# A change to a kernel

A Trainium2 kernel in Tile for eight cores. Each change is traced through the code before it is run; then its result is given, and at the end why.

## The inputs

From the reference program:

~~~python
D_MODEL = 1024
BATCH = 1
SEQ = 512
DEPTH = 2
N_META = 16
CHUNK = 64
SUB = 16
RET_HEADS = 4
RET_DK = 128
RET_DV = 128
GLA_HEADS = 4
GLA_DK = 64
GLA_DV = 128
GLA_GATE_RANK = 16
GLA_TAU = 16.0
D_FF = 2816
CONV_W = 3
ROPE_BASE = 10000.0
EPS = 1e-6
RET_QK = RET_HEADS * RET_DK
RET_V = RET_HEADS * RET_DV
GLA_QK = GLA_HEADS * GLA_DK
GLA_V = GLA_HEADS * GLA_DV
D_MIX = RET_V + GLA_V
IN_SPLITS = (RET_QK, RET_QK, RET_V, RET_V, GLA_QK, GLA_QK, GLA_V, GLA_V, GLA_GATE_RANK)
IN_WIDTH = 2 * RET_QK + 2 * RET_V + 2 * GLA_QK + 2 * GLA_V + GLA_GATE_RANK
kernel_name = "hybrid_retention_gla_convffn"
_drawn_inputs = setup_float32
def setup_float32(seed: int = 0) -> dict:
    key = jax.random.key(0)
    ks = jax.random.split(key, 18)
    nrm = lambda k, shape, s: jax.random.normal(k, shape, jnp.float32) * s
    gain = lambda k, shape: 1.0 + 0.02 * jax.random.normal(k, shape, jnp.float32)
    return {
        "x": nrm(ks[0], (BATCH, SEQ, D_MODEL), 1.0),
        "meta_tokens": nrm(ks[1], (N_META, D_MODEL), 1.0),
        "pre_mix_norm": gain(ks[2], (DEPTH, D_MODEL)),
        "w_in": nrm(ks[3], (DEPTH, D_MODEL, IN_WIDTH), D_MODEL ** -0.5),
        "gla_gate_w2": nrm(ks[4], (DEPTH, GLA_GATE_RANK, GLA_QK), GLA_GATE_RANK ** -0.5),
        "gla_gate_b": nrm(ks[5], (DEPTH, GLA_QK), 0.1),
        "ret_norm_w": gain(ks[6], (DEPTH, RET_V)),
        "gla_norm_w": gain(ks[7], (DEPTH, GLA_V)),
        "w_out": nrm(ks[8], (DEPTH, D_MIX, D_MODEL), D_MIX ** -0.5),
        "post_mix_norm": gain(ks[9], (DEPTH, D_MODEL)),
        "pre_ffn_norm": gain(ks[10], (DEPTH, D_MODEL)),
        "ffn_up": nrm(ks[11], (DEPTH, D_MODEL, 2 * D_FF), D_MODEL ** -0.5),
        "ffn_conv_w": nrm(ks[12], (DEPTH, CONV_W, 2 * D_FF), CONV_W ** -0.5),
        "ffn_conv_b": nrm(ks[13], (DEPTH, 2 * D_FF), 0.02),
        "ffn_down": nrm(ks[14], (DEPTH, D_FF, D_MODEL), D_FF ** -0.5),
        "post_ffn_norm": gain(ks[15], (DEPTH, D_MODEL)),
    }
def setup_float32(seed=0):
    import zlib
    import numpy as np
    out = dict(_drawn_inputs(seed))
    spreads = {}
    factors = {'ret_norm_w': 2.885, 'gla_norm_w': 3.08, 'post_ffn_norm': 2.822}
    for name, (base, spread) in spreads.items():
        noise = np.random.default_rng([zlib.crc32(name.encode()), seed]).standard_normal(out[name].shape)
        drawn = base * np.exp(spread * noise) if base else spread * noise
        out[name] = __import__('jax').numpy.asarray(drawn.astype(out[name].dtype))
    for name, factor in factors.items():
        out[name] = (out[name] * factor).astype(out[name].dtype)
    return out
def setup_inputs():
    return {k: jnp.asarray(v).astype(jnp.bfloat16) for k, v in setup_float32(0).items()}
~~~

## The kernel

This version passes the check below.

~~~python
import numpy as np
import ml_dtypes
from concourse import mybir
import concourse.bass as bass
BF = mybir.dt.bfloat16
F32 = mybir.dt.float32
ACT = mybir.ActivationFunctionType
ALU = mybir.AluOpType
GROUPS = [list(range(8))]
D = 1024
L = 528
DFF = 2816
FT = [128, 128, 96]
EPS = 1e-6
def input_shard_spec():
    return {}
def _tables():
    bf = ml_dtypes.bfloat16
    ident = np.eye(128, dtype=np.float32)
    perm = np.zeros((128, 128), np.float32)
    for m in range(128):
        perm[(m + 64) % 128, m] = 1.0
    mask = np.zeros((128, 64), np.float32)
    for p in range(128):
        mask[p, (p % 64):] = 1.0
    j = np.arange(64)[:, None]
    cols = []
    for t in range(64):
        cols.append((j <= t).astype(np.float32) - (j <= 16 * (t // 16) + 7))
    for a in range(4):
        for t in range(16 * (a + 1)):
            cols.append((j <= 16 * a + 7).astype(np.float32) - (j <= t))
    for t in range(64):
        cols.append((j <= 63).astype(np.float32) - (j <= t))
    for t in range(64):
        cols.append((j <= t).astype(np.float32))
    mx = np.concatenate(cols, axis=1)
    mx = np.concatenate([mx, mx], axis=0)
    jm = np.arange(128)[:, None]
    cols = [(jm <= t).astype(np.float32) - (jm <= 7) for t in range(16)]
    cols += [(jm <= 7).astype(np.float32) - (jm <= t) for t in range(16)]
    cols += [(jm <= 15).astype(np.float32) - (jm <= t) for t in range(16)]
    mm = np.concatenate(cols, axis=1)
    mm[16:] = 0.0
    sel = np.concatenate([(jm < 64).astype(np.float32), (jm >= 64).astype(np.float32)], axis=1)
    common = np.concatenate([ident, perm, mask, mx, mm, sel], axis=1).astype(bf)
    half = 64
    inv = (10000.0 ** (-np.arange(half, dtype=np.float32) / half)).astype(np.float32)
    ang = np.arange(L, dtype=np.float32)[None, :] * inv[:, None]
    c, s = np.cos(ang), np.sin(ang)
    rope = np.zeros((8, 128, 2 * L), np.float32)
    scal = np.zeros((8, 128, 4), np.float32)
    zb = np.zeros((8, 2, 128), np.float32)
    for core in range(8):
        if core < 4:
            rope[core, :64, :L] = c
            rope[core, 64:, :L] = c
            rope[core, :64, L:] = -s
            rope[core, 64:, L:] = s
            scal[core, :, 0] = 128.0 ** -0.5
            scal[core, :, 1] = 1.0
            g = 1.0 - 2.0 ** (-5.0 - core)
            g16 = g ** 16
            z0 = np.log(g16 / (1.0 - g16))
            hi = np.float32(np.float32(z0).astype(bf))
            zb[core, 0, :] = hi
            zb[core, 1, :] = z0 - hi
        else:
            rope[core, :, :L] = 1.0
            scal[core, :64, 0] = 64.0 ** -0.5
            scal[core, :, 2] = 1.0
        scal[core, :, 3] = float(core == 0)
    return common, rope.astype(bf), scal, zb.astype(bf)
def kernel(tc, ins, outs):
    nc = tc.nc
    out = outs[0]
    common, rope, scal, zb = _tables()
    t_common = nc.inline_tensor(common, name="t_common")
    t_rope = nc.inline_tensor(rope, name="t_rope")
    t_scal = nc.inline_tensor(scal, name="t_scal")
    t_zb = nc.inline_tensor(zb, name="t_zb")
    pid = nc.partition_id()
    f = pid // 4
    h = pid - f * 4
    q_off = nc.s_assert_within(pid * 128 + f * 1792 - f * pid * 64, 0, 2304, skip_runtime_bounds_check_because="pid in range(8)")
    k_off = nc.s_assert_within(pid * 128 + 512 + f * 1536 - f * pid * 64, 0, 2560, skip_runtime_bounds_check_because="pid in range(8)")
    v_off = nc.s_assert_within(pid * 128 + 1024 + f * 1024, 0, 2944, skip_runtime_bounds_check_because="pid in range(8)")
    g_off = nc.s_assert_within(pid * 128 + 1536 + f * 1024, 0, 3456, skip_runtime_bounds_check_because="pid in range(8)")
    h64 = nc.s_assert_within(h * 64, 0, 192, skip_runtime_bounds_check_because="pid in range(8)")
    h128 = nc.s_assert_within(h * 128, 0, 384, skip_runtime_bounds_check_because="pid in range(8)")
    f_off = nc.s_assert_within(pid * 352, 0, 2464, skip_runtime_bounds_check_because="pid in range(8)")
    x_off = nc.s_assert_within(pid * 66, 0, 462, skip_runtime_bounds_check_because="pid in range(8)")
    a_off = nc.s_assert_within(pid * 66 + ((8 - pid) // 8) * 16 - 16, 0, 446, skip_runtime_bounds_check_because="pid in range(8)")
    p1 = nc.s_assert_within(pid, 0, 7, skip_runtime_bounds_check_because="pid in range(8)")
    import contextlib
    with contextlib.ExitStack() as es:
        cp = es.enter_context(tc.sbuf_pool(name="const", bufs=1))
        wp = es.enter_context(tc.sbuf_pool(name="wts", bufs=2))
        rp = es.enter_context(tc.sbuf_pool(name="row", bufs=1))
        mp = es.enter_context(tc.sbuf_pool(name="mix", bufs=1))
        sp = es.enter_context(tc.sbuf_pool(name="small", bufs=1))
        ap = es.enter_context(tc.sbuf_pool(name="xch", bufs=1))
        def dep(a, b, cls):
            tc.add_manual_dep(a.ins, b.ins.name, mybir.DependencyInfo(cls, mybir.DependencyReason.DATA), reason="order")
        NOSYNC, SYNC = mybir.DependencyClass.NoSync, mybir.DependencyClass.Sync
        tab = {"cur": None, "acts": []}
        def preload(name):
            p = nc.scalar.preload_act_table_set(name)
            for a in tab["acts"]:
                dep(p, a, NOSYNC)
            tab["cur"], tab["acts"] = p, []
        def act(*a, **kw):
            r = nc.scalar.activation(*a, **kw)
            if tab["cur"] is not None:
                dep(r, tab["cur"], NOSYNC)
            tab["acts"].append(r)
            return r
        xb = cp.tile([50, D], BF, name="xb")
        nc.sync.dma_start(xb[:], ins["x"][0, bass.ds(x_off, 50), :])
        xa = cp.tile([16, D], BF, name="xa")
        nc.sync.dma_start(xa[:], ins["x"][0, bass.ds(a_off, 16), :])
        com = cp.tile([128, 722], BF, name="com")
        nc.scalar.dma_start(com[:, 0:128], t_common[:, 0:128])
        mt = cp.tile([16, D], BF, name="mt")
        nc.scalar.dma_start(mt[:], ins["meta_tokens"][:, :])
        sc = cp.tile([128, 4], F32, name="scal")
        nc.scalar.dma_start(sc[:], t_scal[bass.ds(p1, 1), :, :].rearrange("o p c -> (o p) c"))
        preload("natural_log_exp_and_others")
        ident, perm, mask = com[:, 0:128], com[:, 128:256], com[:, 256:320]
        mx, mm, sel = com[:, 320:672], com[:, 672:720], com[:, 720:722]
        vrow = cp.tile([64, 128], BF, name="vrow")
        for i, nm in enumerate(("pre_mix_norm", "post_mix_norm", "pre_ffn_norm", "post_ffn_norm")):
            nc.gpsimd.dma_start(vrow[16 * i:16 * i + 16, :], ins[nm][:, :].rearrange("l (k p) -> (l k) p", p=128))
        crow = cp.tile([52, 128], BF, name="crow")
        nc.vector.memset(crow[:], 0.0)
        w2l = cp.tile([34, 2, 128], BF, name="w2l")
        nc.vector.memset(w2l[:], 0.0)
        zbt = cp.tile([34, 128], BF, name="zbt")
        nc.vector.memset(zbt[:], 0.0)
        nc.gpsimd.dma_start(w2l[0:16, :, 0:64], ins["gla_gate_w2"][:, :, bass.ds(h64, 64)].rearrange("l r c -> r l c"))
        nc.gpsimd.dma_start(w2l[32:33, :, 0:64], ins["gla_gate_b"][:, bass.ds(h64, 64)].unsqueeze(0))
        nc.gpsimd.dma_start(zbt[32:34, :], t_zb[bass.ds(p1, 1), :, :].rearrange("o p c -> (o p) c"))
        rp_t = cp.tile([128, 2 * L], BF, name="rope")
        wtiles = [{}, {}]
        def gated(ins_, gate):
            if gate is not None:
                dep(ins_, gate, SYNC)
        def load_wi(l, gate=None, gate2=None, mid=None):
            wi = wp.tile([128, 8, 528], BF, name="wi")
            win = ins["w_in"]
            gated(nc.sync.dma_start(wi[:, :, 512:528], win[l, :, 3584:3600].rearrange("(k p) c -> p k c", p=128)), gate)
            wtiles[l]["wi"] = wi
            def part(j, off, g):
                gated(nc.sync.dma_start(wi[:, :, 128 * j:128 * j + 128],
                                        win[l, :, bass.ds(off, 128)].rearrange("(k p) c -> p k c", p=128)), g)
            part(0, q_off, gate)
            part(1, k_off, gate)
            rest = lambda g: (part(2, v_off, g), part(3, g_off, g))
            if mid is None:
                rest(gate)
            return rest
        def load_wo(l, gate=None):
            wo = wp.tile([128, 8, D], BF, name="wo")
            for j in range(4):
                gated(nc.sync.dma_start(wo[:, 2 * j:2 * j + 2, :],
                                        ins["w_out"][l, 256 * j:256 * j + 256, :].rearrange("(k p) c -> p k c", p=128)), gate)
            wtiles[l]["wo"] = wo
        def load_ffn(l, gate=None):
            up = wp.tile([128, 8, 704], BF, name="up")
            for a in range(2):
                for kh_ in range(2):
                    gated(nc.sync.dma_start(up[:, 4 * kh_:4 * kh_ + 4, 352 * a:352 * a + 352],
                                            ins["ffn_up"][l, 512 * kh_:512 * kh_ + 512, bass.ds(f_off + a * DFF, 352)]
                                            .rearrange("(k p) c -> p k c", p=128)), gate)
            dn = wp.tile([128, 3, D], BF, name="dn")
            dsrc = ins["ffn_down"]
            gated(nc.sync.dma_start(dn[:, 0:2, :], dsrc[l, bass.ds(f_off, 256), :].rearrange("(i p) c -> p i c", p=128)), gate)
            gated(nc.sync.dma_start(dn[0:96, 2, :], dsrc[l, bass.ds(f_off + 256, 96), :]), gate)
            wtiles[l]["up"], wtiles[l]["dn"] = up, dn
        wi_rest = load_wi(0, mid=True)
        def load_conv(gate):
            cw = ins["ffn_conv_w"][:, :, :].rearrange("l w (a f) -> l a w f", a=2)
            cbs = ins["ffn_conv_b"][:, :].rearrange("l (a f) -> l a f", a=2)
            for l in range(2):
                for a in range(2):
                    r = 6 * (2 * l + a)
                    gated(nc.sync.dma_start(crow[r:r + 6, :], cw[l, a, :, bass.ds(f_off, 256)].rearrange("w (i p) -> w i p", p=128)), gate)
                    r = 24 + 3 * (2 * l + a)
                    gated(nc.sync.dma_start(crow[r:r + 3, 0:96], cw[l, a, :, bass.ds(f_off + 256, 96)]), gate)
            for l in range(2):
                gated(nc.sync.dma_start(crow[36 + 4 * l:40 + 4 * l, :], cbs[l, :, bass.ds(f_off, 256)].rearrange("a (i p) -> a i p", p=128)), gate)
                gated(nc.sync.dma_start(crow[44 + 2 * l:46 + 2 * l, 0:96], cbs[l, :, bass.ds(f_off + 256, 96)]), gate)
            gated(nc.sync.dma_start(crow[48:50, :], ins["ret_norm_w"][:, bass.ds(h128, 128)]), gate)
            gated(nc.sync.dma_start(crow[50:52, :], ins["gla_norm_w"][:, bass.ds(h128, 128)]), gate)
        ones = cp.tile([128, 128], BF, name="ones")
        nc.vector.memset(ones[:], 1.0)
        zer = cp.tile([128, 320], BF, name="zer")
        nc.vector.memset(zer[:], 0.0)
        epst = cp.tile([128, 1], F32, name="epst")
        nc.vector.memset(epst[:], EPS)
        A2 = cp.tile([128, 4, 128], BF, name="A2")
        nc.vector.memset(A2[:], 0.0)
        hT = rp.tile([128, 8, 66], F32, name="hT")
        hbf = rp.tile([128, 8, 66], BF, name="hbf")
        hw = rp.tile([128, 8, 66], BF, name="hw")
        nv = cp.tile([128, 64], BF, name="nv")
        cv = cp.tile([128, 52], F32, name="cv")
        hw_ = cp.tile([128, 2], F32, name="hnw")
        fid = cp.tile([16, 32], BF, name="fid")
        nc.vector.tensor_scalar_mul(fid[:, 0:16], ident[0:16, 0:16], sc[0:16, 3:4])
        nc.vector.tensor_sub(fid[:, 16:32], ident[0:16, 0:16], fid[:, 0:16])
        with tc.psum_pool(name="ps0", bufs=1) as pp:
            xT = pp.tile([128, 8, 128], F32, name="xT")
            for k in range(8):
                ks = slice(128 * k, 128 * k + 128)
                nc.tensor.matmul(xT[:, k, 16:66], xb[:, ks], ident[0:50, 0:50], start=True, stop=True)
            for k in range(8):
                ks = slice(128 * k, 128 * k + 128)
                nc.tensor.matmul(xT[:, k, 0:16], mt[:, ks], fid[:, 0:16], start=True, stop=False)
                nc.tensor.matmul(xT[:, k, 0:16], xa[:, ks], fid[:, 16:32], start=False, stop=True)
            nc.vector.tensor_copy(hT[:], xT[:, :, 0:66])
            vT = pp.tile([128, 64], BF, name="vT")
            nc.tensor.transpose(vT[:], vrow[:], ident[0:64, 0:64])
            nc.vector.tensor_copy(nv[:], vT[:])
        def late_setup():
            with tc.psum_pool(name="ps1", bufs=1) as pp:
                cT = pp.tile([128, 52], BF, name="cT")
                nc.tensor.transpose(cT[:], crow[:], ident[0:52, 0:52])
                nc.vector.tensor_copy(cv[:], cT[:])
            hd = sp.tile([128, 2], F32, name="hd")
            nc.vector.tensor_sub(hd[:], cv[:, 48:50], cv[:, 50:52])
            nc.vector.scalar_tensor_tensor(hw_[:], hd[:], sc[:, 1:2], cv[:, 50:52], ALU.mult, ALU.add)
        def prep(l):
            w2 = cp.tile([34, 128], BF, name=f"w2_{l}")
            nc.vector.scalar_tensor_tensor(w2[:], w2l[:, l, :], sc[0:34, 2:3], zbt[:], ALU.mult, ALU.add)
            wtiles[l]["w2"] = w2
            wi = wtiles[l]["wi"]
            wz = wp.tile([128, 8, 128], BF, name="wz")
            wgs = mp.tile([16, 8, 128], BF, name="wgs")
            with tc.psum_pool(name=f"pz{l}", bufs=1) as pp:
                wg = pp.tile([16, 8, 128], BF, name="wg")
                for k in range(8):
                    nc.tensor.transpose(wg[:, k, :], wi[:, k, 512:528], ident)
                nc.vector.tensor_copy(wgs[:], wg[:])
                wzp = pp.tile([128, 8, 128], F32, name="wzp")
                for k in range(8):
                    nc.tensor.matmul(wzp[:, k, :], wgs[:, k, :], w2[0:16, :], start=True, stop=True)
                nc.vector.tensor_copy(wz[:], wzp[:])
            wtiles[l]["wz"] = wz
        def centre(l):
            wi = wtiles[l]["wi"]
            rs = sp.tile([128, 8], F32, name="rs")
            nc.vector.reduce_sum(rs[:], wi[:, :, 256:384], axis=mybir.AxisListType.X)
            rs2 = sp.tile([128, 8], F32, name="rs2")
            nc.vector.tensor_scalar(rs2[:], rs[:], sc[:, 1:2], 1.0 / 128.0, ALU.mult, ALU.mult)
            nc.vector.tensor_sub(wi[:, :, 256:384], wi[:, :, 256:384], rs2[:].unsqueeze(2).to_broadcast([128, 8, 128]))
        def conv_col(l, a, w, i):
            if w < 3:
                c = 6 * (2 * l + a) + 2 * w + i if i < 2 else 24 + 3 * (2 * l + a) + w
            else:
                c = 36 + 4 * l + 2 * a + i if i < 2 else 44 + 2 * l + a
            return cv[0:FT[i], c:c + 1]
        def bk(ap66):
            return ap66.unsqueeze(1).to_broadcast([128, 8, 66])
        def bw(col8):
            return col8.unsqueeze(2).to_broadcast([128, 8, 66])
        hss = {}
        last = {}
        def colsum(pp, tag, t):
            ms = pp.tile([128, 66], F32, name=tag)
            for k in range(8):
                last["pe"] = nc.tensor.matmul(ms[:], ones[:], t[:, k, :], start=(k == 0), stop=(k == 7))
            return ms
        def rsq(src, tag, dt_, more=()):
            ln = sp.tile([128, 66], F32, name="ln" + tag)
            act(ln[:], src, ACT.Ln, bias=epst[:], scale=1.0 / D)
            res = []
            for i, d in enumerate((dt_,) + tuple(more)):
                r = sp.tile([128, 66], d, name=f"r{tag}{i}")
                act(r[:], ln[:], ACT.Exp, scale=-0.5)
                res.append(r)
            return res
        def warm(pp, n):
            t = pp.tile([128, 512], F32, name="warm", tag="warm")
            for i in range(n):
                mmi = nc.tensor.matmul(t[:], com[:, 0:128], com[:, 0:512], start=True, stop=True)
                dep(mmi, last["pe"], NOSYNC)
                last["pe"] = mmi
        def send(hw2, r):
            hn = sp.tile([128, 8, 66], BF, name="hn")
            evs = [ap.tile([128, 4, 8, 66], BF, name=f"ev{j}") for j in range(2)]
            for j in range(2):
                last["hn"] = nc.vector.tensor_mul(hn[:, 4 * j:4 * j + 4], hw2[:, 4 * j:4 * j + 4],
                                                  r[:].unsqueeze(1).to_broadcast([128, 4, 66]))
            with tc.collective(replica_groups=GROUPS, shared_outs=[e[:] for e in evs], sems=2) as cc:
                incs = []
                for j in range(2):
                    incs.append(cc.remote_dma_broadcast_einops(
                        evs[j][:], hn[:, 4 * j:4 * j + 4], remote_sem=cc.sems[j], repeat="R p k f -> S p k R f"))
                for j in range(2):
                    cc.wait_inc(cc.sems[j], incs[j], acquire=[evs[j][:]])
            return evs
        def residual(pp, y, w1, w2):
            sq = sp.tile([128, 8, 66], BF, name="sq")
            nc.scalar.activation(sq[:], y, ACT.Square)
            yw = sp.tile([128, 8, 66], BF, name="yw")
            nc.vector.tensor_mul(yw[:], y, bw(w1))
            m1 = colsum(pp, "ms1", sq)
            if w2 is None:
                (r1,) = rsq(m1[:], "a", F32)
                t = sp.tile([128, 8, 66], F32, name="yt")
                for j in range(2):
                    k4 = slice(4 * j, 4 * j + 4)
                    nc.vector.tensor_mul(t[:, k4], yw[:, k4], r1[:].unsqueeze(1).to_broadcast([128, 4, 66]))
                    nc.vector.tensor_add(hbf[:, k4], hT[:, k4], t[:, k4])
                return None
            r1, r1b = rsq(m1[:], "a", F32, (BF,))
            yq = sp.tile([128, 8, 66], BF, name="yq")
            nc.gpsimd.tensor_mul(yq[:], yw[:], yw[:])
            hy = sp.tile([128, 8, 66], BF, name="hy")
            nc.vector.tensor_mul(hy[:], hbf[:], yw[:])
            m2 = colsum(pp, "ms2", hy)
            yww = sp.tile([128, 8, 66], BF, name="yww")
            nc.vector.tensor_mul(yww[:], yw[:], bw(w2))
            m3 = colsum(pp, "ms3", yq)
            a1 = sp.tile([128, 66], F32, name="a1")
            nc.vector.scalar_tensor_tensor(a1[:], m2[:], 2.0, r1[:], ALU.mult, ALU.mult)
            c1 = sp.tile([128, 66], F32, name="cc1")
            nc.vector.tensor_add(c1[:], a1[:], hss["t"][:])
            t2 = sp.tile([128, 8, 66], BF, name="t2r")
            nc.vector.tensor_mul(t2[:], yww[:], bk(r1b[:]))
            hw2 = sp.tile([128, 8, 66], BF, name="hw2")
            b0 = sp.tile([128, 66], F32, name="b0")
            nc.vector.tensor_mul(b0[:], m3[:], r1[:])
            b1 = sp.tile([128, 66], F32, name="b1")
            nc.vector.tensor_mul(b1[:], b0[:], r1[:])
            s = sp.tile([128, 66], F32, name="hss", tag="hssB" if hss.get("i") else "hssA")
            hss["i"] = not hss.get("i")
            nc.vector.tensor_add(s[:], b1[:], c1[:])
            nc.vector.tensor_add(hw2[:], hw[:], t2[:])
            hss["t"] = s
            (r2,) = rsq(s[:], "b", BF)
            warm(pp, 12)
            evs = send(hw2, r2)
            t = sp.tile([128, 8, 66], F32, name="yt")
            nc.vector.tensor_mul(t[:], yw[:], bk(r1[:]))
            nc.vector.tensor_add(hT[:], hT[:], t[:])
            return evs
        def next_w(w):
            nc.gpsimd.tensor_copy(hbf[:], hT[:])
            nc.gpsimd.tensor_mul(hw[:], hT[:], bw(w))
        def first_norm(pp):
            w = nv[:, 0:8]
            sq = sp.tile([128, 8, 66], BF, name="sq")
            nc.scalar.activation(sq[:], hT[:], ACT.Square)
            nc.vector.tensor_mul(hw[:], hT[:], bw(w))
            m = colsum(pp, "ms1", sq)
            s = sp.tile([128, 66], F32, name="hss", tag="hssB")
            nc.vector.tensor_copy(s[:], m[:])
            hss["t"] = s
            (r,) = rsq(m[:], "b", BF)
            return send(hw, r)
        def evk(evs, k):
            return evs[k // 4][:, k % 4].rearrange("p r f -> p (r f)")
        H = ((0, 272), (272, 528))
        def mixer(l, evs):
            W = wtiles[l]
            wi, w2, wo, wz = W["wi"], W["w2"], W["wo"], W["wz"]
            mrg = mp.tile([128, 8, 66], BF, name="mrg")
            mrf = mrg[:].rearrange("p a b -> p (a b)")
            with tc.psum_pool(name=f"pm{l}", bufs=8) as pp:
                def bank(name, shape, dt_=F32):
                    return pp.tile(shape, dt_, name=name, tag="b")
                def tk(c0, n):
                    return slice(16 + 64 * c0, 16 + 64 * (c0 + n))
                def pj(ts, col, k0, k1):
                    for t, (a, b) in zip(ts, H):
                        for k in range(k0, k1):
                            nc.tensor.matmul(t[:, 0:b - a], wi[:, k, col:col + 128], evk(evs, k)[:, a:b], start=(k == 0), stop=(k == 7))
                def two(name):
                    return [bank(f"{name}{i}", [128, 512]) for i in range(2)]
                zps = [bank("zA", [128, 3, 128]), bank("zB", [128, 2, 128])]
                slots = [(0, 0), (0, 1), (0, 2), (1, 0), (1, 1)]
                def zmm(k0, k1):
                    for s_, (t, i) in enumerate(slots):
                        a = 16 + 128 * (s_ - 1) if s_ else 0
                        for k in range(k0, k1):
                            nc.tensor.matmul(zps[t][:, i, :], evk(evs, k)[:, a:a + 128], wz[:, k, :], start=(k == 0), stop=False)
                        if k1 == 8:
                            nc.tensor.matmul(zps[t][:, i, :], ones[32:34, :], w2[32:34, :], start=False, stop=True)
                q = two("q")
                for s_, (t, i) in enumerate(slots):
                    a = 16 + 128 * (s_ - 1) if s_ else 0
                    for k in range(8):
                        nc.tensor.matmul(zps[t][:, i, :], evk(evs, k)[:, a:a + 128], wz[:, k, :], start=(k == 0), stop=False)
                    nc.tensor.matmul(zps[t][:, i, :], ones[32:34, :], w2[32:34, :], start=False, stop=True)
                az = mp.tile([128, 5, 128], F32, name="az")
                tz = mp.tile([128, 5, 128], F32, name="tz")
                la = mp.tile([128, 5, 128], F32, name="la")
                lhi = mp.tile([128, 5, 128], BF, name="lhi")
                llo = mp.tile([128, 5, 128], BF, name="llo")
                for zp, ss in zip(zps, (slice(0, 3), slice(3, 5))):
                    nc.scalar.activation(az[:, ss], zp[:], ACT.Abs)
                    nc.vector.tensor_scalar(tz[:, ss], zp[:], 0.0, -144.0, ALU.min, ALU.max)
                    act(az[:, ss], az[:, ss], ACT.Exp, scale=-1.0)
                    act(az[:, ss], az[:, ss], ACT.Ln, bias=1.0)
                    nc.vector.tensor_sub(lhi[:, ss], tz[:, ss], az[:, ss])
                    nc.vector.tensor_sub(la[:, ss], tz[:, ss], az[:, ss])
                    nc.vector.tensor_sub(llo[:, ss], la[:, ss], lhi[:, ss])
                pj(q, 0, 0, 8)
                kk = two("k")
                pj(kk, 128, 0, 8)
                qb = mp.tile([128, L], BF, name="qb")
                kb = mp.tile([128, L], BF, name="kb")
                for t, (a, b) in zip(q, H):
                    nc.scalar.copy(qb[:, a:b], t[:, 0:b - a])
                for t, (a, b) in zip(kk, H):
                    nc.vector.tensor_scalar_mul(kb[:, a:b], t[:, 0:b - a], sc[:, 0:1])
                ee = mp.tile([128, 8, 352], BF, name="ee")
                em = mp.tile([128, 48], BF, name="em")
                dec = mp.tile([128, 8], F32, name="dec")
                def decay(c):
                    i, rows = 1 + c // 2, slice(64 * (c % 2), 64 * (c % 2) + 64)
                    X = bank("X", [128, 352])
                    nc.tensor.matmul(X[:], lhi[rows, i, :], mx[rows, :], start=True, stop=False)
                    nc.tensor.matmul(X[:], llo[rows, i, :], mx[rows, :], start=False, stop=True)
                    act(ee[:, c, :], X[:], ACT.Exp, scale=1.0 / 16)
                qr = mp.tile([128, L], BF, name="rrq")
                kr = mp.tile([128, L], BF, name="rrk")
                def rope_(src, dst, half, tag):
                    a, b = H[half]
                    t1 = mp.tile([128, 272], BF, name="t1" + tag)
                    nc.gpsimd.tensor_mul(t1[:, 0:b - a], src[:, a:b], rp_t[:, a:b])
                    rps = bank("rps", [128, 512])
                    nc.tensor.matmul(rps[:, 0:b - a], perm, src[:, a:b], start=True, stop=True)
                    t2 = mp.tile([128, 272], BF, name="t2" + tag)
                    nc.vector.tensor_mul(t2[:, 0:b - a], rps[:, 0:b - a], rp_t[:, L + a:L + b])
                    nc.vector.tensor_add(dst[:, a:b], t1[:, 0:b - a], t2[:, 0:b - a])
                qh = mp.tile([128, 8, 64], BF, name="qh")
                kh = mp.tile([128, 8, 160], BF, name="kh")
                kt = mp.tile([128, L], BF, name="kt")
                qt = mp.tile([128, 8, 64], BF, name="qt")
                qm = mp.tile([128, 16], BF, name="qm")
                km = mp.tile([128, 16], BF, name="km")
                offs = [0, 16, 48, 96]
                def x4(ap, hf):
                    return ap[:, tk(4 * hf, 4)].rearrange("p (c j) -> p c j", j=64)
                def apply(hf):
                    cs = slice(4 * hf, 4 * hf + 4)
                    nc.gpsimd.tensor_mul(x4(kt, hf), x4(kr, hf), ee[:, cs, 224:288])
                    if hf == 0:
                        nc.vector.tensor_mul(kt[:, 0:16], kr[:, 0:16], em[:, 32:48])
                    for a in range(4):
                        w = 16 * (a + 1)
                        nc.vector.tensor_mul(kh[:, cs, offs[a]:offs[a] + w], x4(kr, hf)[:, :, 0:w],
                                             ee[:, cs, 64 + offs[a]:64 + offs[a] + w])
                    nc.vector.tensor_mul(qh[:, cs], x4(qr, hf), ee[:, cs, 0:64])
                    if hf == 0:
                        nc.vector.tensor_mul(km[:], kr[:, 0:16], em[:, 16:32])
                        nc.vector.tensor_mul(qm[:], qr[:, 0:16], em[:, 0:16])
                    nc.vector.tensor_mul(qt[:, cs], x4(qr, hf), ee[:, cs, 288:352])
                for hf in range(2):
                    rope_(kb, kr, hf, f"k{hf}")
                    rope_(qb, qr, hf, f"q{hf}")
                    if hf == 0:
                        Xm = bank("Xm", [128, 64])
                        nc.tensor.matmul(Xm[:, 0:48], lhi[0:16, 0, :], mm[0:16, :], start=True, stop=False)
                        nc.tensor.matmul(Xm[:, 0:48], llo[0:16, 0, :], mm[0:16, :], start=False, stop=True)
                        act(em[:], Xm[:, 0:48], ACT.Exp, scale=1.0 / 16)
                    for c in range(4 * hf, 4 * hf + 4):
                        decay(c)
                    apply(hf)
                Xd = bank("Xd", [128, 8])
                for i in range(4):
                    nc.tensor.matmul(Xd[:, 2 * i:2 * i + 2], lhi[:, 1 + i, :], sel, start=True, stop=False)
                    nc.tensor.matmul(Xd[:, 2 * i:2 * i + 2], llo[:, 1 + i, :], sel, start=False, stop=True)
                act(dec[:], Xd[:], ACT.Exp, scale=1.0 / 16)
                v = bank("v", [128, 4, 128])
                for i in range(4):
                    for k in range(8):
                        nc.tensor.matmul(v[:, i, :], evk(evs, k)[:, tk(2 * i, 2)], wi[:, k, 256:384], start=(k == 0), stop=(k == 7))
                vb = mp.tile([128, 4, 128], BF, name="vb")
                nc.scalar.copy(vb[:], v[:])
                vm = bank("vm", [128, 128])
                for k in range(8):
                    nc.tensor.matmul(vm[0:16, :], evk(evs, k)[:, 0:16], wi[:, k, 256:384], start=(k == 0), stop=(k == 7))
                vmb = mp.tile([16, 128], BF, name="vmb")
                nc.scalar.copy(vmb[:], vm[0:16, :])
                ktm = bank("ktm", [128, 128], BF)
                nc.tensor.transpose(ktm[0:16, :], kt[:, 0:16], ident)
                ktmb = mp.tile([16, 128], BF, name="ktmb")
                nc.scalar.copy(ktmb[:], ktm[0:16, :])
                ktb = mp.tile([128, 4, 128], BF, name="ktb")
                kvm = bank("kvm", [128, 128])
                nc.tensor.matmul(kvm[:], ktmb[:], vmb[:], start=True, stop=True)
                S = sp.tile([128, 128], F32, name="S", tag="S0")
                nc.vector.tensor_copy(S[:], kvm[:])
                sts = []
                kvs = [bank("kv", [128, 4, 128]) for _ in range(2)]
                for hf in range(2):
                    ktp = bank("ktp", [128, 2, 128], BF)
                    for ii in range(2):
                        nc.tensor.transpose(ktp[:, ii, :], kt[:, tk(4 * hf + 2 * ii, 2)], ident)
                    nc.scalar.copy(ktb[:, 2 * hf:2 * hf + 2, :], ktp[:])
                    for cc_ in range(4):
                        c = 4 * hf + cc_
                        if c < 7:
                            i, rows = c // 2, slice(64 * (c % 2), 64 * (c % 2) + 64)
                            nc.tensor.matmul(kvs[c % 2][:, c // 2, :], ktb[rows, i, :], vb[rows, i, :], start=True, stop=True)
                    for cc_ in range(4):
                        c = 4 * hf + cc_
                        Sb = mp.tile([128, 128], BF, name=f"Sb{c}")
                        nc.scalar.copy(Sb[:], S[:])
                        sts.append(Sb)
                        if c < 7:
                            S2 = sp.tile([128, 128], F32, name="S", tag=f"S{(c + 1) % 2}")
                            nc.vector.scalar_tensor_tensor(S2[:], S[:], dec[:, c:c + 1], kvs[c % 2][:, c // 2, :], ALU.mult, ALU.add)
                            S = S2
                for hf in range(2):
                    at = bank("at", [128, 3, 64])
                    nw = 192 if hf == 0 else 128
                    nc.tensor.matmul(at[:].rearrange("p a b -> p (a b)")[:, 0:nw], zer[:, 0:128], zer[:, 0:nw], start=True, stop=True)
                    for ii in range(2):
                        for a in range(4):
                            for qd in range(2):
                                for j in range(2):
                                    c = 4 * hf + 2 * ii + j
                                    n = 16 * a + 8 * (qd + 1)
                                    t0 = 16 * a + 8 * qd
                                    nc.tensor.matmul(at[64 * j:64 * j + n, ii, t0:t0 + 8], kh[:, c, offs[a]:offs[a] + n],
                                                     qh[:, c, t0:t0 + 8], start=True, stop=True)
                    if hf == 0:
                        for qd in range(2):
                            n = 8 * (qd + 1)
                            nc.tensor.matmul(at[0:n, 2, 8 * qd:8 * qd + 8], km[:, 0:n], qm[:, 8 * qd:8 * qd + 8], start=True, stop=True)
                        am = mp.tile([16, 16], BF, name="am")
                        nc.vector.tensor_mul(am[:], at[0:16, 2, 0:16], mask[0:16, 0:16])
                    for j in range(2):
                        ps_ = slice(64 * j, 64 * j + 64)
                        nc.vector.tensor_mul(A2[ps_, 2 * hf:2 * hf + 2, 64 * j:64 * j + 64], at[ps_, 0:2, :],
                                             mask[ps_, :].unsqueeze(1).to_broadcast([64, 2, 64]))
                g = two("g")
                pj(g, 384, 0, 8)
                gsw = mp.tile([128, L], BF, name="gsw")
                gc = mp.tile([128, L], BF, name="gc")
                ge = mp.tile([128, L], F32, name="ge")
                gs = mp.tile([128, L], BF, name="gs")
                for t, (a, b) in zip(g, H):
                    nc.vector.tensor_scalar_max(gc[:, a:b], t[:, 0:b - a], -80.0)
                act(ge[:], gc[:], ACT.Exp, scale=-1.0)
                act(ge[:], ge[:], ACT.Ln, bias=1.0)
                act(gs[:], ge[:], ACT.Exp, scale=-1.0)
                nc.gpsimd.tensor_mul(gsw[:], gc[:], gs[:])
                for hf, (lo_, hi_) in enumerate(H):
                    n = hi_ - lo_
                    o = bank("o", [128, 512])
                    base = 16 if hf == 0 else 0
                    if hf == 0:
                        nc.tensor.matmul(o[:, 0:16], vmb[:], am[:], start=True, stop=True)
                    for ii in range(2):
                        i = 2 * hf + ii
                        p0 = base + 128 * ii
                        nc.tensor.matmul(o[:, p0:p0 + 128], vb[:, i, :], A2[:, i, :], start=True, stop=False)
                        for j in range(2):
                            c = 2 * i + j
                            nc.tensor.matmul(o[:, p0 + 64 * j:p0 + 64 * j + 64], sts[c][:], qt[:, c, :], start=False, stop=(j == 1))
                    sq = mp.tile([128, 272], BF, name=f"osq{hf}")
                    nc.scalar.activation(sq[:, 0:n], o[:, 0:n], ACT.Square)
                    ms = bank("oms", [128, 512])
                    last["pe"] = nc.tensor.matmul(ms[:, 0:n], ones[:], sq[:, 0:n], start=True, stop=True)
                    ln = mp.tile([128, 272], F32, name=f"oln{hf}")
                    act(ln[:, 0:n], ms[:, 0:n], ACT.Ln, bias=epst[:], scale=1.0 / 128)
                    r = mp.tile([128, 272], BF, name=f"orr{hf}")
                    act(r[:, 0:n], ln[:, 0:n], ACT.Exp, scale=-0.5)
                    gr = mp.tile([128, 272], BF, name=f"gr{hf}")
                    nc.vector.tensor_mul(gr[:, 0:n], r[:, 0:n], gsw[:, lo_:hi_])
                    nc.vector.scalar_tensor_tensor(mrf[:, lo_:hi_], o[:, 0:n], hw_[:, l:l + 1], gr[:, 0:n], ALU.mult, ALU.mult)
            mr = ap.tile([128, 8, 66], BF, name="mr")
            with tc.psum_pool(name=f"po{l}", bufs=1) as pp:
                warm(pp, 10)
                with tc.collective(replica_groups=GROUPS, shared_outs=[mr[:]], sems=1) as cc:
                    inc = cc.remote_dma_broadcast_einops(mr[:], mrg[:], remote_sem=cc.sems[0], rearrange="R p S f -> S p R f")
                    cc.wait_inc(cc.sems[0], inc, acquire=[mr[:]])
                y = pp.tile([128, 8, 128], F32, name="y")
                for m in range(8):
                    for k in range(8):
                        nc.tensor.matmul(y[:, m, 0:66], wo[:, k, 128 * m:128 * m + 128], mr[:, k, :], start=(k == 0), stop=(k == 7))
                evs = residual(pp, y[:, :, 0:66], nv[:, 16 + 8 * l:24 + 8 * l], nv[:, 32 + 8 * l:40 + 8 * l])
            if l == 0:
                next_w(nv[:, 8:16])
            return evs
        def ffn(l, evs):
            up, dn = wtiles[l]["up"], wtiles[l]["dn"]
            preload("gelu_apprx_tanh_and_others")
            acts = []
            part = mp.tile([128, 8, 8, 66], BF, name="part", tag="ee")
            with tc.psum_pool(name=f"pf{l}", bufs=4) as pp:
                for i in range(3):
                    m = FT[i]
                    cs = []
                    for a in range(2):
                        u = pp.tile([128, 2, 512], F32, name="u", tag="pj")
                        col = 352 * a + 128 * i
                        for hh in range(2):
                            for k in range(8):
                                nc.tensor.matmul(u[0:m, hh, 0:264], up[:, k, col:col + m], evk(evs, k)[:, 264 * hh:264 * hh + 264],
                                                 start=(k == 0), stop=(k == 7))
                        ub = mp.tile([128, 2 + L], BF, name="ub", tag=("qb", "kb", "gc")[(2 * i + a) % 3])
                        nc.gpsimd.memset(ub[0:m, 0:2], 0.0)
                        nc.scalar.copy(ub[0:m, 2:].rearrange("p (a b) -> p a b", a=2), u[0:m, :, 0:264])
                        c0 = mp.tile([128, L], F32, name="c0", tag=("az", "tz", "la")[(2 * i + a) % 3])
                        nc.scalar.activation(c0[0:m], ub[0:m, 2:], ACT.Identity, bias=conv_col(l, a, 3, i), scale=conv_col(l, a, 2, i))
                        nc.vector.scalar_tensor_tensor(c0[0:m], ub[0:m, 1:1 + L], conv_col(l, a, 1, i), c0[0:m], ALU.mult, ALU.add)
                        c1 = mp.tile([128, L], BF if a else F32, name="c1", tag=("ge", "c1x", "gs", "gsw")[2 * a + i % 2])
                        nc.vector.scalar_tensor_tensor(c1[0:m], ub[0:m, 0:L], conv_col(l, a, 0, i), c0[0:m], ALU.mult, ALU.add)
                        cs.append(c1)
                    ge = mp.tile([128, L], BF, name="gel", tag=("rrq", "rrk")[i % 2])
                    act(ge[0:m], cs[0][0:m], ACT.Gelu_apprx_tanh)
                    at_ = mp.tile([128, 8, 66], BF, name=f"act{i}")
                    nc.vector.tensor_mul(at_[0:m].rearrange("p a b -> p (a b)"), ge[0:m], cs[1][0:m])
                    acts.append(at_)
                preload("natural_log_exp_and_others")
                rcv = [ap.tile([128, 8, 2, 66], BF, name=f"rc{j}") for j in range(4)]
                yps = {}
                def down(m, parts):
                    if m not in yps:
                        yps[m] = pp.tile([128, 2, 512], F32, name="yp", tag="pj")
                    for hh in range(2):
                        for i in parts:
                            nc.tensor.matmul(yps[m][:, hh, 0:264], dn[0:FT[i], i, 128 * m:128 * m + 128],
                                             acts[i][0:FT[i], 4 * hh:4 * hh + 4, :], start=(i == 0), stop=(i == 2))
                with tc.collective(replica_groups=GROUPS, shared_outs=[t[:] for t in rcv], sems=4) as cc:
                    incs = []
                    for m in range(4):
                        down(m, (0, 1))
                    for m in range(8):
                        down(m, (2,) if m < 4 else (0, 1, 2))
                        pv = part[:, m].rearrange("p s f -> p (s f)").rearrange("p (a b) -> p a b", a=2)
                        if m % 2:
                            nc.vector.tensor_copy(pv, yps[m][:, :, 0:264])
                            incs.append(cc.remote_dma_broadcast_einops(
                                rcv[m // 2][:], part[:, m - 1:m + 1], remote_sem=cc.sems[m // 2],
                                rearrange="R p m S f -> S p R m f"))
                        else:
                            nc.scalar.copy(pv, yps[m][:, :, 0:264])
                    for j in range(4):
                        cc.wait_inc(cc.sems[j], incs[j], acquire=[rcv[j][:]])
            with tc.psum_pool(name=f"pd{l}", bufs=1) as pp:
                y = pp.tile([128, 8, 128], F32, name="yd")
                for j in range(4):
                    for r in range(8):
                        nc.tensor.matmul(y[:, 2 * j:2 * j + 2, 0:66], ident, rcv[j][:, r], start=(r == 0), stop=(r == 7))
                evs = residual(pp, y[:, :, 0:66], nv[:, 48 + 8 * l:56 + 8 * l], None if l else nv[:, 8:16])
                if l == 0:
                    return evs
                fins = [wp.tile([66, 8, 512], BF, name=f"fin{j}", tag=("wo", "up")[j]) for j in range(2)]
                with tc.collective(replica_groups=GROUPS, shared_outs=[t[:] for t in fins], sems=2) as cc:
                    incs = []
                    for j in range(2):
                        fo = pp.tile([66, 4, 128], BF, name=f"fo{j}")
                        for k in range(4):
                            nc.tensor.transpose(fo[:, k, :], hbf[:, 4 * j + k, :], ident)
                        fs = mp.tile([66, 512], BF, name=f"fs{j}")
                        nc.scalar.copy(fs[:], fo[:].rearrange("p a b -> p (a b)"))
                        incs.append(cc.remote_dma_broadcast_einops(fins[j][:], fs[:], remote_sem=cc.sems[j], repeat="R p f -> S p R f"))
                    for j in range(2):
                        cc.wait_inc(cc.sems[j], incs[j], acquire=[fins[j][:]])
                for j in range(2):
                    cols = slice(512 * j, 512 * j + 512)
                    nc.sync.dma_start(out[0, 50:512, cols].rearrange("(r p) f -> p r f", p=66), fins[j][:, 1:8, :])
                    nc.scalar.dma_start(out[0, 0:50, cols], fins[j][16:66, 0, :])
        with tc.psum_pool(name="psn", bufs=1) as pp:
            evs = first_norm(pp)
        wi_rest(last["hn"])
        nc.sync.dma_start(com[:, 128:722], t_common[:, 128:722])
        nc.sync.dma_start(rp_t[:], t_rope[bass.ds(p1, 1), :, :].rearrange("o p c -> (o p) c"))
        prep(0)
        centre(0)
        next_w(nv[:, 32:40])
        gm = cp.tile([1, 4], BF, name="gm")
        g0 = nc.vector.tensor_copy(gm[:, 0:1], evs[1][0:1, 0, 0, 0:1])
        load_wo(0, g0)
        load_conv(g0)
        load_ffn(0, g0)
        load_wi(1, g0)
        late_setup()
        evs = mixer(0, evs)
        g1 = nc.vector.tensor_copy(gm[:, 1:2], evs[1][0:1, 0, 0, 0:1])
        load_wo(1, g1)
        prep(1)
        centre(1)
        evs = ffn(0, evs)
        next_w(nv[:, 40:48])
        g2 = nc.vector.tensor_copy(gm[:, 2:3], evs[1][0:1, 0, 0, 0:1])
        load_ffn(1, g2)
        evs = mixer(1, evs)
        ffn(1, evs)
~~~

## The check

Each version is built for the chip and then run in the instruction-level simulator with its race detector on. The run must end, and the outputs must be finite and agree with the reference within bounds. A version can fail by a data race, a semaphore race, a deadlock, NaN or inf, wrong values, a read of memory that it has not written, or a refusal by the build. The simulator fills memory that was never written with NaN and refuses most reads of bytes that still belong to an earlier tile. Tile gives a tile its slot at its first write; tiles of one tag take their slots in the order in which the code first writes them, while other ready work may be reordered; a deadlock over slots is found when the kernel is built. The race detector takes semaphore waits and drains, with what follows from them, as order. Queue order serves between TensorE's matmuls and transposes, except in the row-tile case below; on another engine it does not order a compute instruction's write after an earlier compute instruction's read, whatever the distance. It also counts as data races, when nothing orders them, two engines on one PSUM bank and 32-partition quadrant, reads included; two matmuls from different row tiles of one tiling mode into one bank and quadrant; and two Pool instructions in which different Q7 cores both read or both write the same 16 partitions, the cores being counted from each operand's start partition. A wait on an engine's compute instruction covers its earlier compute instructions. Most reads of SBUF or PSUM bytes last written under another tensor's name are refused, padding included.

## Change 1, to the kernel above

~~~diff
--- before.py
+++ after.py
@@ -121,16 +121,16 @@
         nc.sync.dma_start(xa[:], ins["x"][0, bass.ds(a_off, 16), :])
         com = cp.tile([128, 722], BF, name="com")
         nc.scalar.dma_start(com[:, 0:128], t_common[:, 0:128])
+        vrow = cp.tile([64, 128], BF, name="vrow")
         mt = cp.tile([16, D], BF, name="mt")
         nc.scalar.dma_start(mt[:], ins["meta_tokens"][:, :])
         sc = cp.tile([128, 4], F32, name="scal")
         nc.scalar.dma_start(sc[:], t_scal[bass.ds(p1, 1), :, :].rearrange("o p c -> (o p) c"))
-        preload("natural_log_exp_and_others")
         ident, perm, mask = com[:, 0:128], com[:, 128:256], com[:, 256:320]
         mx, mm, sel = com[:, 320:672], com[:, 672:720], com[:, 720:722]
-        vrow = cp.tile([64, 128], BF, name="vrow")
         for i, nm in enumerate(("pre_mix_norm", "post_mix_norm", "pre_ffn_norm", "post_ffn_norm")):
-            nc.gpsimd.dma_start(vrow[16 * i:16 * i + 16, :], ins[nm][:, :].rearrange("l (k p) -> (l k) p", p=128))
+            (nc.gpsimd if i else nc.scalar).dma_start(vrow[16 * i:16 * i + 16, :], ins[nm][:, :].rearrange("l (k p) -> (l k) p", p=128))
+        preload("natural_log_exp_and_others")
         crow = cp.tile([52, 128], BF, name="crow")
         nc.vector.memset(crow[:], 0.0)
         w2l = cp.tile([34, 2, 128], BF, name="w2l")
@@ -142,6 +142,7 @@
         nc.gpsimd.dma_start(zbt[32:34, :], t_zb[bass.ds(p1, 1), :, :].rearrange("o p c -> (o p) c"))
         rp_t = cp.tile([128, 2 * L], BF, name="rope")
         wtiles = [{}, {}]
+        last = {}
         def gated(ins_, gate):
             if gate is not None:
                 dep(ins_, gate, SYNC)
@@ -194,7 +195,7 @@
             gated(nc.sync.dma_start(crow[50:52, :], ins["gla_norm_w"][:, bass.ds(h128, 128)]), gate)
         ones = cp.tile([128, 128], BF, name="ones")
         nc.vector.memset(ones[:], 1.0)
-        zer = cp.tile([128, 320], BF, name="zer")
+        zer = cp.tile([128, 512], BF, name="zer")
         nc.vector.memset(zer[:], 0.0)
         epst = cp.tile([128, 1], F32, name="epst")
         nc.vector.memset(epst[:], EPS)
@@ -220,16 +221,23 @@
                 nc.tensor.matmul(xT[:, k, 0:16], xa[:, ks], fid[:, 16:32], start=False, stop=True)
             nc.vector.tensor_copy(hT[:], xT[:, :, 0:66])
             vT = pp.tile([128, 64], BF, name="vT")
-            nc.tensor.transpose(vT[:], vrow[:], ident[0:64, 0:64])
-            nc.vector.tensor_copy(nv[:], vT[:])
-        def late_setup():
-            with tc.psum_pool(name="ps1", bufs=1) as pp:
-                cT = pp.tile([128, 52], BF, name="cT")
-                nc.tensor.transpose(cT[:], crow[:], ident[0:52, 0:52])
-                nc.vector.tensor_copy(cv[:], cT[:])
+            nc.tensor.transpose(vT[:, 0:16], vrow[0:16, :], ident[0:16, 0:16])
+            nc.vector.tensor_copy(nv[:, 0:16], vT[:, 0:16])
+        def late_norms():
+            with tc.psum_pool(name="ps2", bufs=1) as pp:
+                vT = pp.tile([128, 64], BF, name="vT2")
+                nc.tensor.transpose(vT[:], vrow[:], ident[0:64, 0:64])
+                nc.vector.tensor_copy(nv[:, 16:64], vT[:, 16:64])
+        def late_setup(cT):
+            nc.tensor.transpose(cT, crow[:], ident[0:52, 0:52])
+            nc.vector.tensor_copy(cv[:], cT)
             hd = sp.tile([128, 2], F32, name="hd")
             nc.vector.tensor_sub(hd[:], cv[:, 48:50], cv[:, 50:52])
             nc.vector.scalar_tensor_tensor(hw_[:], hd[:], sc[:, 1:2], cv[:, 50:52], ALU.mult, ALU.add)
+        def after(ins_, key):
+            if key in last:
+                dep(ins_, last[key], NOSYNC)
+            return ins_
         def prep(l):
             w2 = cp.tile([34, 128], BF, name=f"w2_{l}")
             nc.vector.scalar_tensor_tensor(w2[:], w2l[:, l, :], sc[0:34, 2:3], zbt[:], ALU.mult, ALU.add)
@@ -240,20 +248,23 @@
             with tc.psum_pool(name=f"pz{l}", bufs=1) as pp:
                 wg = pp.tile([16, 8, 128], BF, name="wg")
                 for k in range(8):
-                    nc.tensor.transpose(wg[:, k, :], wi[:, k, 512:528], ident)
-                nc.vector.tensor_copy(wgs[:], wg[:])
+                    last["pe"] = after(nc.tensor.transpose(wg[:, k, :], wi[:, k, 512:528], ident), "pe")
+                after(nc.vector.tensor_copy(wgs[:], wg[:]), "dve")
                 wzp = pp.tile([128, 8, 128], F32, name="wzp")
                 for k in range(8):
-                    nc.tensor.matmul(wzp[:, k, :], wgs[:, k, :], w2[0:16, :], start=True, stop=True)
-                nc.vector.tensor_copy(wz[:], wzp[:])
+                    last["pe"] = after(nc.tensor.matmul(wzp[:, k, :], wgs[:, k, :], w2[0:16, :], start=True, stop=True), "pe")
+                for k in range(0, 8, 4):
+                    after(nc.vector.tensor_copy(wz[:, k:k + 4], wzp[:, k:k + 4]), "dve")
             wtiles[l]["wz"] = wz
         def centre(l):
             wi = wtiles[l]["wi"]
-            rs = sp.tile([128, 8], F32, name="rs")
-            nc.vector.reduce_sum(rs[:], wi[:, :, 256:384], axis=mybir.AxisListType.X)
-            rs2 = sp.tile([128, 8], F32, name="rs2")
-            nc.vector.tensor_scalar(rs2[:], rs[:], sc[:, 1:2], 1.0 / 128.0, ALU.mult, ALU.mult)
-            nc.vector.tensor_sub(wi[:, :, 256:384], wi[:, :, 256:384], rs2[:].unsqueeze(2).to_broadcast([128, 8, 128]))
+            for k in range(0, 8, 2):
+                wv = wi[:, k:k + 2, 256:384]
+                rs = sp.tile([128, 2], F32, name=f"rs{k}")
+                after(nc.vector.reduce_sum(rs[:], wv, axis=mybir.AxisListType.X), "dve")
+                rs2 = sp.tile([128, 2], F32, name=f"rt{k}")
+                after(nc.vector.tensor_scalar(rs2[:], rs[:], sc[:, 1:2], 1.0 / 128.0, ALU.mult, ALU.mult), "dve")
+                (nc.gpsimd if l == 0 else nc.vector).tensor_sub(wv, wv, rs2[:].unsqueeze(2).to_broadcast([128, 2, 128]))
         def conv_col(l, a, w, i):
             if w < 3:
                 c = 6 * (2 * l + a) + 2 * w + i if i < 2 else 24 + 3 * (2 * l + a) + w
@@ -265,7 +276,6 @@
         def bw(col8):
             return col8.unsqueeze(2).to_broadcast([128, 8, 66])
         hss = {}
-        last = {}
         def colsum(pp, tag, t):
             ms = pp.tile([128, 66], F32, name=tag)
             for k in range(8):
@@ -283,7 +293,7 @@
         def warm(pp, n):
             t = pp.tile([128, 512], F32, name="warm", tag="warm")
             for i in range(n):
-                mmi = nc.tensor.matmul(t[:], com[:, 0:128], com[:, 0:512], start=True, stop=True)
+                mmi = nc.tensor.matmul(t[:], ones[:], zer[:], start=True, stop=True)
                 dep(mmi, last["pe"], NOSYNC)
                 last["pe"] = mmi
         def send(hw2, r):
@@ -359,6 +369,7 @@
             nc.vector.tensor_copy(s[:], m[:])
             hss["t"] = s
             (r,) = rsq(m[:], "b", BF)
+            warm(pp, 14)
             return send(hw, r)
         def evk(evs, k):
             return evs[k // 4][:, k % 4].rearrange("p r f -> p (r f)")
@@ -539,6 +550,8 @@
                         ps_ = slice(64 * j, 64 * j + 64)
                         nc.vector.tensor_mul(A2[ps_, 2 * hf:2 * hf + 2, 64 * j:64 * j + 64], at[ps_, 0:2, :],
                                              mask[ps_, :].unsqueeze(1).to_broadcast([64, 2, 64]))
+                if l == 0:
+                    late_setup(bank("cT", [128, 52], BF)[:])
                 g = two("g")
                 pj(g, 384, 0, 8)
                 gsw = mp.tile([128, L], BF, name="gsw")
@@ -574,7 +587,7 @@
                     act(r[:, 0:n], ln[:, 0:n], ACT.Exp, scale=-0.5)
                     gr = mp.tile([128, 272], BF, name=f"gr{hf}")
                     nc.vector.tensor_mul(gr[:, 0:n], r[:, 0:n], gsw[:, lo_:hi_])
-                    nc.vector.scalar_tensor_tensor(mrf[:, lo_:hi_], o[:, 0:n], hw_[:, l:l + 1], gr[:, 0:n], ALU.mult, ALU.mult)
+                    last["dve"] = nc.vector.scalar_tensor_tensor(mrf[:, lo_:hi_], o[:, 0:n], hw_[:, l:l + 1], gr[:, 0:n], ALU.mult, ALU.mult)
             mr = ap.tile([128, 8, 66], BF, name="mr")
             with tc.psum_pool(name=f"po{l}", bufs=1) as pp:
                 warm(pp, 10)
@@ -675,23 +688,23 @@
         nc.sync.dma_start(com[:, 128:722], t_common[:, 128:722])
         nc.sync.dma_start(rp_t[:], t_rope[bass.ds(p1, 1), :, :].rearrange("o p c -> (o p) c"))
         prep(0)
+        late_norms()
         centre(0)
         next_w(nv[:, 32:40])
         gm = cp.tile([1, 4], BF, name="gm")
-        g0 = nc.vector.tensor_copy(gm[:, 0:1], evs[1][0:1, 0, 0, 0:1])
+        g0 = nc.gpsimd.tensor_copy(gm[:, 0:1], evs[1][0:1, 0, 0, 0:1])
+        load_conv(g0)
         load_wo(0, g0)
-        load_conv(g0)
         load_ffn(0, g0)
         load_wi(1, g0)
-        late_setup()
         evs = mixer(0, evs)
-        g1 = nc.vector.tensor_copy(gm[:, 1:2], evs[1][0:1, 0, 0, 0:1])
-        load_wo(1, g1)
         prep(1)
         centre(1)
+        g1 = nc.gpsimd.tensor_copy(gm[:, 1:2], evs[1][0:1, 0, 0, 0:1])
+        load_wo(1, g1)
         evs = ffn(0, evs)
         next_w(nv[:, 40:48])
-        g2 = nc.vector.tensor_copy(gm[:, 2:3], evs[1][0:1, 0, 0, 0:1])
+        g2 = nc.gpsimd.tensor_copy(gm[:, 2:3], evs[1][0:1, 0, 0, 0:1])
         load_ffn(1, g2)
         evs = mixer(1, evs)
         ffn(1, evs)
~~~

### Trace

1. Hunks in order.
 - Start: `vrow` moves up, its rows 0:16 load on the scalar queue, and `preload` follows those DMAs. `last` moves up.
 - `zer` grows from 320 to 512 columns.
 - The first `vT` transpose covers only 16 rows and columns. New `late_norms` (pool `ps2`, tile `vT2`) fills `nv[:, 16:64]`. `late_setup` takes a PSUM AP. New `after`.
 - `prep` gains NoSync edges, and the `wz` copy is split in two. `centre` runs in four pieces of two k, with a Pool subtract for layer 0.
 - `warm` multiplies `ones` by `zer`. `first_norm` gains 14 warm matmuls.
 - The mixer calls `late_setup` with a tile of tag `b` and records `last["dve"]`.
 - Tail: `late_norms` is added, the gates go to Pool, and the loads and `g1` are reordered.

2. Does every byte of `vrow` have a writer before its reads? The loop still runs i = 0..3: i = 0 writes rows 0:16 by scalar, and i = 1..3 write rows 16:64 by gpsimd. Neither casts, so HWDGE is legal for i = 0. The early transpose reads `vrow[0:16, :]` with a 16x16 identity and writes `vT[:, 0:16]`, and the copy reads exactly those columns. `late_norms` transposes all 64 rows and reads `vT[:, 16:64]`, all written under the name `vT2`. No unwritten byte is read.

3. Which `nv` columns are read before `late_norms`? `first_norm` uses `nv[:, 0:8]`, which the early copy wrote. `next_w(nv[:, 32:40])` stands after `late_norms()` in the code. `residual` reads 16 + 8l, 32 + 8l and 48 + 8l, and layer 0's ffn also reads 8:16. `vrow` holds four norms of 16 rows each, so `pre_mix_norm` is 0:16 as before. The values are unchanged.

4. Is `preload` in its new place still ahead of every table function? `tab["cur"]` is set before the first `act` call, which is in `rsq` under `first_norm`. `tab["acts"]` is empty at that time, so no edge is lost.

5. `warm` now reads `ones[:]` [128,128] and `zer[:]` [128,512]. Both are fully memset by VectorE under those names. The output is [128,512] fp32, 2048 bytes, one bank. In `psn` the tiles are `ms1` (one bank) and `warm` (one bank), 2 of 8. `dep(mmi, last["pe"], NOSYNC)` needs the key, and `colsum` has just set it. The products are zeros and nobody reads them. The other use of `zer`, `zer[:, 0:nw]` with nw of 192 or 128, lies inside the tile.

6. Space: `zer` grows by 384 bytes per partition, and the eight small `rs`/`rt` tiles replace two. Counted roughly, const is 14.4 KB, wts 2 x 44,288 = 88,576 bytes, row 4.2 KB, mix 59 KB, small 14.8 KB and xch 18 KB, about 199,000 bytes against about 212,992. The margin is some 14,000 bytes, so there is no refusal here.

7. `after` in `prep(0)`: could an edge point at itself or forward? In `last["pe"] = after(nc.tensor.transpose(...), "pe")` the instruction is created first, the edge goes to the old `last["pe"]`, and only then is the key overwritten. For k = 0 the target is the fourteenth warm matmul; for k = 1 it is transpose 0; for matmul k = 7 it is matmul k = 6. Each edge points backwards on one engine. `last["dve"]` does not exist yet, and `if key in last` skips it.

8. In `prep(1)` the "pe" target is the last warm matmul of `residual`, and the "dve" target is the hf = 1 `scalar_tensor_tensor` into `mrf`. Both precede in program order on their own engine, TensorE and VectorE. Does a Pool instruction ever receive a "dve" edge? In `centre` the subtract is not wrapped in `after`. No cycle comes from these edges.

9. The `wz` copy: `wzp` is [128,8,128] fp32, 4096 bytes, two banks. `wzp[:, 0:4]` is 2048 bytes, bank one; `wzp[:, 4:8]` is bank two. While VectorE reads the first, TensorE may write k = 4..7 in the other. The Trainium skill's PSUM page, on bank collisions, reports that pairs on different banks run clean. A same-bank pair of two engines inside one tensor is serialized by Tile's bank tracking. Both halves of `wz` are written.

10. `centre(0)`: for k = 0, `wv = wi[:, 0:2, 256:384]`; VectorE writes `rs0` and `rt0`; Pool runs `tensor_sub(wv, wv, ...)` with a broadcast [128,2,128]. The last piece is k = 6, columns 6:8, so all eight are covered. All operands are SBUF, which Pool can reach, and all start at partition 0, so each Q7 core keeps its own 16 partitions. Across engines the reduce precedes the subtract through `rs2`, and the mixer's matmuls on columns 256:384 depend on the Pool write by Tile's tracking. The mean per k is taken over the same 128 columns as before.

11. `late_setup(bank("cT", [128, 52], BF)[:])`: can the slot deadlock? Tag `b` has 8 slots. First-write order near it is kv, kv, ktp, ktp, at, at, cT, g, g, o. Its release needs the VectorE copy to `cv`, which needs `crow`, which needs the `load_conv` DMAs gated by `g0`. `g0` needs only the evs that entered the mixer. Nothing upstream waits for a later tile of tag `b`, so the chain ends.

12. Stale bytes in `cT`? The transpose writes 52 bf16 columns, an even count with unit step, and the copy reads those 52. The skill's PSUM page says a PE transpose of 2-byte elements pairs slots into words; 26 whole words fit. The next tenants of the slot open with `start=True`. Then `hw_` is written in the same call, before `hw_[:, l:l + 1]` is read in the o loop, and `cv` before the ffn's `conv_col`. The move keeps writer before reader.

13. Gates on Pool: `g0 = nc.gpsimd.tensor_copy(gm[:, 0:1], evs[1][0:1, 0, 0, 0:1])` reads and writes partition 0 in SBUF; columns 0:1, 1:2 and 2:3 are disjoint. Could this read of `evs[1]` be overtaken by the next `send` into slot `ev1`? The copy is traced before the next `ev1` tile is written, so the release covers it. Could Pool stall on it while peers need Pool? The copy waits only for evs whose senders need signals from the earlier collective, already given; rcv's signals are not a condition of that arrival.

14. Load order: `load_conv` before `load_wo` on the sync queue; wo, up, dn and wi all have a second slot. `load_wo(1, g1)` after `centre(1)` still precedes `mixer(1)`. `prep(1)` reads `wi` of layer 1, loaded under `load_wi(1, g0)`. The fin tiles take `wo` and `up` slots in the same tag order as before.

15. Weighing: no place leaves a race, a missing writer or a cycle. The riskiest new access is the `cT` transpose in the shared tag `b`, whose slot and data chain is closed by `load_conv(g0)` standing ahead of `mixer(0, evs)`. Next is the Pool in-place subtract, closed by the `rs2` dependency and equal partitions. What the builder does with the added NoSync edges rests on their all pointing backwards. The forecast is that the version passes.

Verdict before the run: it passes the check (chance of passing: 88 in 100).

### Result

The version passed the check.

## Why change 1 passed

A near version read memory that it had not written, or went out of bounds:

~~~text
concourse.bass_interp.WorkerFailure: Worker process crashed during simulation: 1 (exit code 1), 2 (exit code 1), 3 (exit code 1), 4 (exit code 1), 5 (exit code 1), 6 (exit code 1), 7 (exit code 1), 8 (exit code 1)
Worker 1 raised RuntimeError: Attempt to read data for sbuf tensor com_123 (id: 8) accessed memory that's partially uninitialized
(The other workers' errors are in this exception's `raised`, and on stderr.)
~~~

From that version to this one:

~~~diff
--- before.py
+++ after.py
@@ -196,5 +196,5 @@
         ones = cp.tile([128, 128], BF, name="ones")
         nc.vector.memset(ones[:], 1.0)
-        zer = cp.tile([128, 320], BF, name="zer")
+        zer = cp.tile([128, 512], BF, name="zer")
         nc.vector.memset(zer[:], 0.0)
         epst = cp.tile([128, 1], F32, name="epst")
@@ -294,5 +294,5 @@
             t = pp.tile([128, 512], F32, name="warm", tag="warm")
             for i in range(n):
-                mmi = nc.tensor.matmul(t[:], com[:, 0:128], com[:, 0:512], start=True, stop=True)
+                mmi = nc.tensor.matmul(t[:], ones[:], zer[:], start=True, stop=True)
                 dep(mmi, last["pe"], NOSYNC)
                 last["pe"] = mmi
~~~

The easiest place to break was the fourteen warm-up matmuls that `first_norm` gains through `warm(pp, 14)`. They are issued before the tail's `nc.sync.dma_start(com[:, 128:722], t_common[:, 128:722])`; until then only `com[:, 0:128]` has a writer.

The near version kept `com[:, 0:512]` as the moving operand, so columns 128:512 were read with no earlier write. Its message names `com_123` as "partially uninitialized". It does not print the reader, but the only differing lines are the `warm` operands and the width of `zer`, so the reader is very likely the first warm-up matmul. The rule, from the check and that message, is that most reads of SBUF or PSUM, a matmul's moving operand included, need an earlier write of all their bytes.

This version reads `ones[:]` and `zer[:]`. `nc.vector.memset(ones[:], 1.0)` and `nc.vector.memset(zer[:], 0.0)` cover both wholly and stand earlier. `zer` had to grow from 320 to 512 columns to fill the 512-column output.

The old operand line also stands in the starting kernel. It was protected there because `warm` was first called in the mixer, after the tail load of `com` in program order.

On a chip. No chip run of this version is shown, and a pass in the simulator leaves that open.

The trace in hindsight. Step 5 decided it: both operands are "fully memset by VectorE under those names". It does not mention that the old moving operand, `com[:, 0:512]`, would have had only its first 128 columns loaded at that call.

Step 11 is false in "First-write order near it is kv, kv, ktp, ktp, at, at": within hf 0 the `ktp` transposes come before any `kvs` matmul, so the order is ktp, kv, kv, ktp, at, at. Its conclusion stands, since `cT` still follows both `at` tiles and its chain ends at `g0`.

The pass settles, for the checker, the slot doubt of step 11, the Pool subtract of step 10, the Pool gates of step 13 and the added edges of steps 7 and 8. The space sum of step 6 recounts to about the same total.

To carry over. When a helper call is added earlier in a kernel, check each operand slice it reads against the writes that stand before the new call, as with a constant tile loaded in two parts.
